# A change to a kernel

A Trainium2 kernel in raw Bass. Each change is traced through the code before it is run; then its result is given, and at the end why.

## The inputs

From the reference program:

~~~python
D_MODEL = 1024
BATCH = 1
SEQ = 512
DEPTH = 2
NORM_EPS = 1e-6
N_BUCKETS = 32
MAX_DISTANCE = 128
N_ATTN_HEADS = 8
SSM_HEADS = 8
SSM_HEAD_DIM = 64
SSM_D_INNER = SSM_HEADS * SSM_HEAD_DIM
SSM_GROUPS = 2
SSM_STATE = 128
SSM_CONV = 4
SSM_CHUNK = 128
SSM_CONV_CH = SSM_D_INNER + 2 * SSM_GROUPS * SSM_STATE
DSA_HEADS = N_ATTN_HEADS
DSA_HEAD_DIM = 64
IDX_HEADS = 4
IDX_DIM = 64
DSA_TOPK = 256
DSA_Q_BLOCK = 128
EVEN_SPLITS = (SSM_D_INNER, SSM_CONV_CH, SSM_HEADS, DSA_HEADS * DSA_HEAD_DIM, DSA_HEAD_DIM, DSA_HEAD_DIM, IDX_HEADS * IDX_DIM, IDX_DIM, IDX_HEADS)
EVEN_COLS = sum(EVEN_SPLITS)
EVEN_MIX = SSM_D_INNER + DSA_HEADS * DSA_HEAD_DIM
NSA_HEADS = N_ATTN_HEADS
NSA_KV_GROUPS = 2
NSA_HEAD_DIM = 128
NSA_KV_DIM = NSA_KV_GROUPS * NSA_HEAD_DIM
CMP_BLOCK = 32
CMP_STRIDE = 16
SEL_BLOCK = 64
SEL_TOPN = 16
WINDOW = 512
NSA_Q_BLOCK = 32
ODD_SPLITS = (NSA_HEADS * NSA_HEAD_DIM,) + (NSA_KV_DIM,) * 6 + (3 * NSA_HEADS,)
ODD_COLS = sum(ODD_SPLITS)
~~~

The reference program's inputs, by name, type and shape:

~~~text
x: float32 [1, 512, 1024]
rel_bias: float32 [32, 8]
attn_norm: float32 [2, 1024]
ffn_norm: float32 [2, 1024]
even_w_in: float32 [1, 1024, 2508]
even_conv_w: float32 [1, 4, 1024]
even_conv_b: float32 [1, 1024]
even_dt_bias: float32 [1, 8]
even_a_log: float32 [1, 8]
even_d_skip: float32 [1, 8]
even_ssm_norm: float32 [1, 512]
even_q_norm: float32 [1, 64]
even_k_norm: float32 [1, 64]
even_w_out: float32 [1, 1024, 1024]
odd_w_in: float32 [1, 1024, 2584]
odd_q_norm: float32 [1, 128]
odd_kc_norm: float32 [1, 128]
odd_ks_norm: float32 [1, 128]
odd_kw_norm: float32 [1, 128]
odd_cmp_pos_k: float32 [1, 32, 128]
odd_cmp_pos_v: float32 [1, 32, 128]
odd_cmp_k_w1: float32 [1, 4096, 128]
odd_cmp_k_w2: float32 [1, 128, 128]
odd_cmp_v_w1: float32 [1, 4096, 128]
odd_cmp_v_w2: float32 [1, 128, 128]
odd_w_out: float32 [1, 1024, 1024]
moe_router_group: float32 [2, 1024, 4]
moe_router_expert: float32 [2, 4, 1024, 8]
moe_w_gate: float32 [2, 32, 1024, 512]
moe_w_up: float32 [2, 32, 1024, 512]
moe_w_down: float32 [2, 32, 512, 1024]
~~~

## The kernel

This version passes the check below. Parts that the changes do not touch are left out, as marked.

~~~python
from contextlib import ExitStack, contextmanager
import numpy as np
import concourse.bass as bass
from concourse import mybir
F32 = mybir.dt.float32
BF16 = mybir.dt.bfloat16
I32 = mybir.dt.int32
ALU = mybir.AluOpType
ACT = mybir.ActivationFunctionType
AX = mybir.AxisListType
P = 128
SEQ, DM = 512, 1024
NT = SEQ // P
KD = DM // P
EPS = 1e-6
NEG = -1e30
CLAMP = 1e20
TAKEN = -3e38
NB, HEADS = 32, 8
BIAS_W = 2 * SEQ
TW = SEQ + P * (NT - 1)
SH, SD, SN, SG = 8, 64, 128, 2
DI = SH * SD
# ... lines 24 to 27 left out
IH, ID = 4, 64
# ... lines 29 to 40 left out
OG, OD = 2, 128
HPG = HEADS // OG
CB, CS = 32, 16
NC = (SEQ - CB) // CS + 1
OKV = OG * OD
C_OK = HEADS * OD
# ... lines 47 to 50 left out
NE = MG * EPG
FF = 512
NA = 2 * SEQ
CAP = 64
# ... lines 55 to 60 left out
EW = 2 * KD * FF + (FF // P) * DM
RING = 3
# ... lines 63 to 67 left out
O_ROWS = O_HT + KD * SEQ
ARENA = O_ROWS + NT * DM
# ... lines 70 to 87 left out
        self.eng, self.sem, self.n, self.term = eng, sem, 0, None
# ... lines 89 to 122 left out
    def sb(self, name, shape, dt=F32):
        return self.ctx.enter_context(self.nc.sbuf_tensor(name, shape, dt))
# ... lines 125 to 129 left out
def bcast_rows(ap, n, parts=P):
    return bass.AP(ap.tensor, ap.offset, [[0, parts], [1, n]])
def split(ap, *dims):
    names = "abcd"[:len(dims)]
    return ap.rearrange(f"p ({' '.join(names)}) -> p {' '.join(names)}", **dict(zip(names, dims)))
def build(nc, ins, out):
    ctx = ExitStack()
    with ctx:
        ctx.enter_context(nc.allow_non_contiguous_dma(reason="small parameters, channels onto partitions"))
        env = Env(nc, ctx)
        sb, S = env.sb, env.s
        dram = lambda name, shape: nc.dram_tensor(name, shape, F32, kind="Internal").ap()
        arena = sb("arena", [P, ARENA])
        bank = [ctx.enter_context(nc.psum_tensor(f"bank{n}", [P, 512], F32)) for n in range(8)]
        def at(off, *dims):
            n = int(np.prod(dims))
            return split(arena[:, off:off + n], *dims) if len(dims) > 1 else arena[:, off:off + n]
        bias_row_d = dram("bias_row_d", [HEADS, BIAS_W])
        y_d = [dram(f"y_d{n}", [2 * NA, 512]) for n in range(2)]
        ident = sb("ident", [P, P])
# ... lines 150 to 161 left out
        y_row = sb("y_row", [P, 2, NT])
# ... lines 163 to 168 stand in the diff
            return ap.bitcast(BF16)
        HB = DM // 2
        spare = [at(O_HT + n * HB, HB) for n in range(8)]
        parts = [[half_of(spare[n]) for n in range(4)],
# ... lines 173 to 176 left out
        gcol = sb("gcol", [P, KD])
        ss1 = sb("ss1", [P, NT])
        router_w = [sb(f"router_w{n}", [P, KD, NR]) for n in range(2)]
# ... lines 180 to 200 stand in the diff
            pool.wait_ge(S("m_rw"), past("m_rw") + 16 * 6 * (L + 1))
            nc.gpsimd.tensor_tensor(router_w[L][:], router_w[L][:], gcol[:].unsqueeze(2).broadcast_to((P, KD, NR)),
                                    ALU.mult).then_inc(S("m_rws"), 1)
            for i in range(NT):
                pool.wait_ge(S("mix_sq"), NT * (2 * L + 1) + i + 1)
# ... lines 206 to 253 stand in the diff
                self.weigh, self.finish, self.order = weigh, finish, order
                self.NB = len(branches(*order[0]))
                self.seq, self.tail = list(turns.get(-1, [])), turns["tail"]
# ... lines 257 to 283 left out
                eng.wait_ge(self.sem(f"copied_{u['copy']}"), u["copied"])
# ... lines 285 to 292 left out
            def mixed(self, eng, i):
                for u in self.all:
                    if "src" in u and u["tile"] == i:
# ... lines 296 to 307 left out
            def turn(self, pe, u):
# ... lines 309 to 316 left out
                else:
                    self.finished(pe, u["needs"])
                    if u["ready"]:
                        pe.wait_ge(*u["ready"])
                    for k in range(4):
                        mm = nc.tensor.transpose(b[:, k * P:(k + 1) * P], u["src"][:, k * P:(k + 1) * P], ident[:])
                mm.then_inc(self.sem("tr"), 1)
            def values(self, pe, u):
                self.copied(pe, u)
                if u["b"] == 0:
# ... lines 327 to 332 stand in the diff
            def pe(self, pe):
# ... lines 334 to 345 left out
            def copy_out(self, eng, u):
                eng.wait_ge(self.sem("tr"), u["n"] + 1)
                b = bank[2 + u["n"] % 2]
                if "m" in u:
                    if u["a"] - 2 >= self.base["a"]:
                        eng.wait_ge(self.sem("pv"), u["a"] - 1)
                    w, nk = min(P, u["L"]), len(self.tiles(u))
                    d, s_ = self.pT[0:w, u["a"] % 2, 0:nk, :], split(b[0:w, 0:nk * P], nk, P)
                else:
                    d, s_ = u["dst"], split(b[:, :], 4, P)
                ins_ = nc.scalar.activation(d, s_, ACT.Copy) if u["copy"] == "act" else nc.vector.tensor_copy(d, s_)
                ins_.then_inc(self.sem(f"copied_{u['copy']}"), 1)
            def act(self, act):
                for t in range(len(self.all) + 2):
                    if t >= 2 and self.all[t - 2]["copy"] == "act":
                        self.copy_out(act, self.all[t - 2])
                    if t < len(self.seq) and "m" in self.seq[t]:
# ... lines 363 to 367 left out
                        nc.scalar.activation(p, p, ACT.Exp, bias=self.negm[:, u["a"] % 4:u["a"] % 4 + 1], scale=-1.0,
                                             accum_out=self.sums[:, u["m"] % 4, u["b"]:u["b"] + 1]).then_inc(self.sem("ex"), 1)
            def dve(self, dve, link):
                N = len(self.seq)
                for t in range(N + 5):
                    if t < N and "m" in self.seq[t]:
# ... lines 374 to 378 left out
                        ins_ = nc.vector.tensor_tensor_reduce(
                            out=self.p[:, u["a"] % 4, 0:L], in0=score_bank[u["a"] % 4][:, 0:L], in1=u["bias"],
                            scale=-1.0, scalar=3e38, op0=ALU.add, op1=ALU.min, accum_out=negm)
                        if u.get("clamp"):
                            link(ins_)
                            ins_ = nc.vector.tensor_scalar(negm, negm, CLAMP, None, ALU.min)
# ... lines 385 to 473 left out
        def outproj_act(act, tag, L):
            nt = f"m{L}n"
# ... lines 476 to 482 stand in the diff
                nc.scalar.activation(parts[0][i], rows[:, i, :], ACT.Copy).then_inc(S("m_hi"), 1)
            for n, i in enumerate(TILES):
                squares(0, i, n)
# ... lines 486 to 496 stand in the diff
            for half in range(2):
                for i in range(NT):
                    n = half * NT + i
                    dve.wait_ge(S(f"{tag}_mm"), past(f"{tag}_mm") + n + 1)
                    xs = xt[:, i if half else TILES[i], half * 512:(half + 1) * 512]
# ... lines 502 to 511 stand in the diff
            ks = (slice(0, 2) if act else slice(2, 4)) if n == MIX_LAST else slice(0, 4)
            d = mT[:, 4 * half + ks.start:4 * half + ks.stop, i * P:(i + 1) * P]
            b = split(mix_turn_bank(n, ks.start)[:, :], 4, P)[:, ks, :]
            ins_ = nc.scalar.activation(d, b, ACT.Copy) if act else nc.vector.tensor_copy(d, b)
            ins_.then_inc(S("mix_out0" if act else "mix_out1"), 1)
        def rest_part(dve, L, i):
            dve.wait_ge(S("m_hi"), NT * L + i + 1)
            nc.vector.tensor_tensor(rows[:, i, :], rows[:, i, :], parts[0][i], ALU.subtract).then_inc(S("m_rest"), 1)
# ... lines 520 to 532 stand in the diff
        xtok = at(e0, NT, DI)
# ... lines 534 to 566 left out
        rows_m = at(O_ROWS, 2, NT, DI)
        mixT = at(2 * EW, KD, SEQ)
# ... lines 569 to 586 left out
        def load_chunk(sp, c, chunks, src, bufs, tag, done_jobs):
            nbuf = len(bufs)
            if c >= nbuf:
                sp.wait_ge(S(f"{tag}_mm"), past(f"{tag}_mm") + done_jobs[c - nbuf])
            off = 0
            for c0, n in chunks[c]:
                sp.dma_start(bufs[c % nbuf][:, :, off:off + n],
                             src[:, c0:c0 + n].rearrange("(k p) c -> p k c", p=P)).then_inc(S(f"{tag}_w{c}"), 16)
# ... lines 595 to 602 stand in the diff
                             w_in[:, c0:c0 + n].rearrange("(k p) c -> p k c", p=P)).then_inc(S("ep_wkv"), 16)
            sp.wait_ge(S("relb_ones"), 1)
            sp.dma_start(relb[0:NB, :], ins["rel_bias"]).then_inc(S("table_in"), 16)
            sp.dma_start(table[0:NB + 1, :], ins["bucket_table"]).then_inc(S("table_in"), 16)
            load_chunk(sp, 1, EV_CHUNKS, w_in, ew, "ep", CHUNK_JOBS)
            sp.dma_start(conv_b[:], ins["even_conv_b"][0].rearrange("(c p) -> p c", p=P)).then_inc(S("par_in"), 16)
            for k in range(TAPS):
                sp.dma_start(conv_w[:, k, :],
                             ins["even_conv_w"][0, k].rearrange("(c p) -> p c", p=P)).then_inc(S("par_in"), 16)
# ... lines 612 to 624 left out
            sp.dma_start(ssm_gain, bcast_rows(ins["even_ssm_norm"][0], DI)).then_inc(S("ssm_gain_in"), 16)
            sp.wait_ge(S("ep_mm"), J_END)
            sp.dma_start(e_wo[0], ins["even_w_out"][0, :, 0:512].rearrange("(k p) c -> p k c", p=P)).then_inc(S("eo_w0"), 16)
            sp.wait_ge(S("ssm_row"), NT)
            sp.dma_start(e_wo[1], ins["even_w_out"][0, :, 512:1024].rearrange("(k p) c -> p k c", p=P)).then_inc(S("eo_w1"), 16)
        def load_bias(sp, done):
            src = bass.AP(bias_row_d.tensor, 0, [[1, P], [BIAS_W, HEADS], [1, TW]])
# ... lines 632 to 638 stand in the diff
                    pe.wait_ge(S("ep_ev"), n - 3)
                for mm_args in mms:
                    for k in range(KD):
# ... lines 642 to 798 left out
        def softplus(act):
            act.wait_ge(S("dt_abs"), 1)
            nc.scalar.activation(dt_e[:], dt_e[:], ACT.Exp, scale=-1.0).then_inc(S("dt_exp"), 1)
            nc.scalar.activation(a_log[:], a_log[:], ACT.Exp).then_inc(S("a_exp"), 1)
# ... lines 803 to 811 stand in the diff
                                     ACT.Copy).then_inc(S("brow"), 1)
            def ev(n, dst, src, scale=1.0):
# ... lines 814 to 818 left out
            for j in range(2):
                n = J_KV + j
                ev(n, kvd[:, 2 * j:2 * j + 2, :], split(bank[n % 4][:, 0:2 * TOK], 2, TOK)).then_inc(S("ep_ev"), 1)
            turned(act, "n0")
            def score_relus(i):
                for h in range(IH):
# ... lines 825 to 828 left out
                    nc.scalar.activation(relu[:, u % 4, 0:L], bank[4 + u % 4][:, 0:L], ACT.Relu,
                                         scale=float(ID * IH) ** -0.5).then_inc(S("ix_relu"), 1)
            act.wait_ge(S("pads"), 1)
            for c in range(CT):
# ... lines 833 to 842 left out
                for k in range(TAPS):
                    nc.scalar.activation(tap[c % 2][:, k - 1, :] if k else xbcS[:, c, :], xbcT[:, c, k:k + SEQ], ACT.Copy,
                                         scale=conv_w[:, k, c:c + 1]).then_inc(S("taps"), 1)
# ... lines 846 to 867 left out
            def decays(i):
                if i >= 2:
                    act.wait_ge(S("yd_mm"), i - 1)
                for g in range(SG):
                    act.wait_ge(S("abc_mm"), 2 * i + g + 1)
                    for h in range(4):
                        hh = 4 * g + h
                        ins_ = nc.scalar.activation(seg[i % 2][:, g, h, :], bank[6 + g][:, h * P:(h + 1) * P], ACT.Relu,
# ... lines 876 to 906 left out
        def even_pool(pool):
# ... lines 908 to 912 left out
            g_ = nc.gpsimd
# ... lines 914 to 934 left out
            g_.tensor_copy(identb[:], ident[:]).then_inc(S("consts"), 1)
# ... lines 936 to 941 left out
            for c in range(CT):
                pool.wait_ge(S("taps"), TAPS * (c + 1))
                for k in range(1, TAPS):
                    ins_ = g_.tensor_tensor(xbcS[:, c, :], xbcS[:, c, :], tap[c % 2][:, k - 1, :], ALU.add)
# ... lines 946 to 950 left out
            def head_norm(n, sums):
# ... lines 952 to 955 left out
                g_.tensor_tensor(sums, sums, half, ALU.pow).then_inc(S("ssq_rstd"), 1)
            head_norm(0, ssq[:, :, HEADS:])
            for i in range(NT):
                head_norm(i + 1, ssq[:, i:i + 1, 0:HEADS])
                pool.wait_ge(S("y_sq"), 2 * i + 2)
                g_.tensor_scalar(ssg[:], ssg[:], 1.0 / (DI // SG), EPS, ALU.mult, ALU.add).then_inc(S("y_ms"), 1)
                pool.wait_ge(S("y_ms"), i + 1)
                g_.tensor_tensor(ssg[:], ssg[:], nhalf[:, 0:2], ALU.pow).then_inc(S("y_rstd"), 1)
            even_att.pool(pool)
        def heads_bc(ap, w):
# ... lines 966 to 974 stand in the diff
            link(v_.tensor_scalar(dt_e[:], dt[:], -1.0, None, ALU.mult))
            v_.tensor_tensor(dt_e[:], dt_e[:], dt[:], ALU.max).then_inc(S("dt_abs"), 1)
            for u, (i, h) in enumerate(SC):
# ... lines 978 to 1018 left out
            def ssm_row(i):
                dve.wait_ge(S("y_rstd"), i + 1)
                for g in range(SG):
                    cs = slice(g * 256, (g + 1) * 256)
                    ins_ = v_.scalar_tensor_tensor(rows_m[:, 0, i, cs], y_t[:, cs], ssg[:, g:g + 1], ssm_gain[:, cs],
# ... lines 1024 to 1086 left out
        def mix_turn(tile, half, src, dst, needs, copy, ready=None):
            return dict(tile=tile, src=src, dst=dst[:, 4 * half:4 * half + 4, tile * P:(tile + 1) * P], needs=needs, copy=copy,
                        ready=ready)
        def even_branches(i, j):
            L, units = (i + 1) * P, []
            for q in range(2):
                r = slice(q * HD, (q + 1) * HD)
                units.append(dict(L=L, D=HD, paired=True, q=eqT[r, j, i * P:(i + 1) * P], k=k2[r, 0:L], bias=tile_bias(2 * j + q, i),
                                  v=lambda kt: kvd[:, kt, O_V:O_V + HD], copy=("act", "dve")[q]))
# ... lines 1096 to 1108 stand in the diff
        O_KROWS = o0
        krows = at(o0, 2, NT, OKV); o0 += 2 * NT * OKV
        ojunk = at(o0, OKV)
# ... lines 1112 to 1116 left out
        blk = [at(o0 + q * OG * CB * NC, CB, OG * NC) for q in range(2)]
        o_work = o0
        o0 += 2 * OG * CB * NC
# ... lines 1120 to 1126 stand in the diff
        cw1 = [at(0, CB, OD), at(HEADS * TW, CB, OD)]
        o_wo = [hT, ow[0]]
        o_mixT = at(O_OW + KD * 512, KD, SEQ)
# ... lines 1130 to 1137 left out
        w_odd = ins["odd_w_in"][0]
        OD_CHUNKS = [[(C_OK, 512)], [(C_OK + 512, 256), (C_OK + 1024, 256)], [(C_OK + 768, 256), (C_OK + 1280, 256)],
                     [(C_GL, 3 * HEADS)], [(0, 512)], [(512, 512)]]
        K_C, K_K, K_V, K_G, K_Q, K_END = 0, 4, 8, 12, 13, 21
        OD_JOBS = [K_K, K_V, K_G, K_Q, K_Q + 4, K_END]
        def odd_sp(sp):
# ... lines 1144 to 1148 left out
            for n, name in enumerate(("odd_cmp_pos_k", "odd_cmp_pos_v")):
                sp.dma_start(posT[:, n, :], ins[name][0].rearrange("r d -> d r")).then_inc(S("opar_in"), 16)
            for n, name in enumerate(("odd_cmp_k_w2", "odd_cmp_v_w2")):
                sp.dma_start(cw2[:, n, :], ins[name][0]).then_inc(S("opar_in"), 16)
# ... lines 1153 to 1157 left out
            sp.dma_start(o_wo[1], ins["odd_w_out"][0, :, 512:1024].rearrange("(k p) c -> p k c", p=P)).then_inc(S("oo_w1"), 16)
            sp.wait_ge(S("op_mm"), past("op_mm") + K_END)
# ... lines 1160 to 1169 stand in the diff
                    pe.wait_ge(S("op_ev"), past("op_ev") + n - 3)
                for o, lhs, rhs in runs:
                    for k in range(KD):
# ... lines 1173 to 1239 left out
            pe.wait_ge(S("kcT"), past("kcT") + 1)
            pe.wait_ge(S("oq_out"), past("oq_out") + 2 * NT)
# ... lines 1242 to 1250 stand in the diff
            for j in range(4):
                ev(K_C + j, cT[:, j // 2, j % 2, :], bank[j][:, :])
            for dst, first in ((krows, K_K), (vv, K_V)):
                for i in range(NT):
                    ev(first + i, dst[:, :, i, :], split(bank[(first + i) % 4][:, :], 2, OKV))
            for q in range(2):
                act.wait_ge(S("c_hid"), past("c_hid") + q + 1)
                nc.scalar.activation(hidT_c[:, q, :], bank[6 + q][:, 0:OG * NC], ACT.Silu).then_inc(S("hid_c"), 1)
# ... lines 1259 to 1266 left out
            for i in range(NT):
                for q in range(2):
                    act.wait_ge(S("ok_turned"), past("ok_turned") + 2 * i + q + 1)
                    nc.scalar.activation(kT[:, q, :, i * P:(i + 1) * P], split(bank[4 + q][:, 0:2 * P], OG, P), ACT.Copy,
                                         scale=qk_gain[:, 1 + q:2 + q]).then_inc(S("ok_out"), 1)
            act.wait_ge(S("gl_sum"), 1)
            nc.scalar.activation(gl[:], gl[:], ACT.Exp, scale=-1.0).then_inc(S("gl_exp"), 1)
# ... lines 1274 to 1280 stand in the diff
            act.wait_ge(S("qscale"), past("qscale") + 1)
            for half in range(2):
                for i in range(NT):
                    n = NT * half + i
                    act.wait_ge(S("oq_turned"), past("oq_turned") + n + 1)
                    nc.scalar.activation(oqT[:, 4 * half:4 * half + 4, i * P:(i + 1) * P], split(bank[2 + n % 2][:, :], 4, P),
                                         ACT.Copy, scale=qk_gain[:, 0:1]).then_inc(S("oq_out"), 1)
            odd_att.act(act)
            outproj_act(act, "oo", 1)
# ... lines 1290 to 1295 stand in the diff
                pool.wait_ge(S("oss"), past("oss") + done)
                o = oss[:, :, cols]
                g_.tensor_scalar(o, o, 1.0 / OD, EPS, ALU.mult, ALU.add).then_inc(S("oss_ms"), 1)
                pool.wait_ge(S("oss_ms"), past("oss_ms") + n)
                g_.tensor_tensor(o, o, split(nhalf[:, 0:4 * NT], NT, 4), ALU.pow).then_inc(S("oss_rstd"), 1)
# ... lines 1301 to 1303 left out
            g_.tensor_scalar(kc_ss[:], kc_ss[:], 1.0 / OD, EPS, ALU.mult, ALU.add).then_inc(S("kc_ms"), 1)
            pool.wait_ge(S("kc_ms"), past("kc_ms") + 1)
            g_.tensor_tensor(kc_ss[:], kc_ss[:], nhalf[0:NC, 0:OG], ALU.pow).then_inc(S("kc_rstd"), 1)
            head_rstd(3, 3 * NT, slice(4, 8))
            pool.wait_ge(S("gates"), 1)
# ... lines 1309 to 1315 stand in the diff
                    k_ = krows[:, q, i, :]
                    link(v_.tensor_tensor(ojunk, k_, k_, ALU.mult))
                    ins_ = v_.tensor_reduce(oss[:, i, HEADS + 2 * q:HEADS + 2 * q + 2], split(ojunk, OG, OD), AX.X, ALU.add)
                    if q == 0:
                        link(ins_)
                    else:
                        ins_.then_inc(S("oss"), 1)
                        dve.wait_ge(S("oss"), past("oss") + i + 1)
            dve.wait_ge(S("opar_in"), past("opar_in") + 16 * 8)
            for q in range(2):
                for g in range(OG):
                    src = cT[:, q, g, :]
# ... lines 1328 to 1373 left out
        def odd_finish(a, dve, link, u):
            y, c_, b_ = rows[:, u["i"], u["j"] * OD:(u["j"] + 1) * OD], a.coef[:, u["m"] % 4, :], bank[4 + u["m"] % 2]
            link(nc.vector.tensor_scalar(y, b_[:, 0:OD], c_[:, 0:1], None, ALU.mult))
            link(nc.vector.scalar_tensor_tensor(y, b_[:, OD:2 * OD], c_[:, 1:2], y, ALU.mult, ALU.add))
            return nc.vector.scalar_tensor_tensor(y, b_[:, 2 * OD:3 * OD], c_[:, 2:3], y, ALU.mult, ALU.add)
# ... lines 1379 to 1398 stand in the diff
        more_i = sb("more_i", [P, 1 + NX], I32)
# ... lines 1400 to 1414 left out
        wd = [at(u * EW + 2 * KD * FF, FF // P, DM) for u in range(RING)]
# ... lines 1416 to 1442 left out
        def one_half(sp, t, layer, e, u, n, h):
            src = ins[("moe_w_gate", "moe_w_up")[n]][layer, bass.ds(e, 1), h * 512:(h + 1) * 512].rearrange("e (p j) f -> p e (j f)", j=4)
# ... lines 1445 to 1448 left out
        def down_weights(sp, t, layer, e, u):
            src = ins["moe_w_down"][layer, bass.ds(e, 1)].rearrange("e (h p j) d -> p (e h) (j d)", h=2, j=2)
# ... lines 1451 to 1560 left out
        def per_expert(eng, L, body, first=None):
# ... lines 1562 to 1567 left out
            with eng.Fori(1, TRIPS) as it:
                for u in range(RING):
                    one(it * RING + u, it, u, 2)
            for u in range(NE - RING * TRIPS):
                one(RING * TRIPS + u, TRIPS, u, NE - 1 - RING * TRIPS - u)
# ... lines 1573 to 1579 stand in the diff
            with eng.If(n > 0):
# ... lines 1581 to 1592 left out
            with eng.Else():
                if none:
                    none()
# ... lines 1596 to 1604 stand in the diff
            sp.dma_start(gcol[:], ins["ffn_norm"][L].rearrange("(k p) -> p k", p=P)).then_inc(S(f"{t}_rw"), 16)
            sp.dma_start(router_w[L][:, :, 0:MG], ins["moe_router_group"][L].rearrange("(k p) g -> p k g", p=P)).then_inc(S(f"{t}_rw"), 16)
            for g in range(MG):
                sp.dma_start(router_w[L][:, :, MG + g * EPG:MG + (g + 1) * EPG],
                             ins["moe_router_expert"][L, g].rearrange("(k p) e -> p k e", p=P)).then_inc(S(f"{t}_rw"), 16)
# ... lines 1610 to 1612 left out
            sp.wait_ge(S(f"{mixed}_add"), past(f"{mixed}_add") + 2 * NT)
# ... lines 1614 to 1638 left out
            def body(j):
                sp.wait_ge(S(f"{x}_step"), j * X_STEPS + 1)
                e = sp.value_load(more_i[0:1, bass.ds(j + 1, 1)], min_val=0, max_val=NE - 1)
# ... lines 1642 to 1649 stand in the diff
            if L == 0:
                pe.sem_inc(S(f"{t}_dn"), 1)
                pe.sem_inc(S(f"{t}_hturn"), 1)
                pe.sem_inc(S(f"{t}_xturn"), 1)
# ... lines 1654 to 1662 left out
            pe.wait_ge(S(f"{t}_ones"), L * NE + 1)
# ... lines 1664 to 1675 stand in the diff
            def slot_names():
# ... lines 1677 to 1754 left out
        def moe_pool(pool, L):
# ... lines 1756 to 1763 left out
            def more(j):
# ... lines 1765 to 1767 left out
                pool.wait_ge(S(f"{x}_yout"), 16 * (j + 1))
                pool.sem_inc(S(f"{x}_step"), 1)
            further(pool, t, L, more)
        def moe_dve(dve, L, link):
            t, x = "m", f"mx{L}"
            v_ = nc.vector
            if L == 0:
                dve.sem_inc(S(f"{t}_hid"), 1)
                dve.sem_inc(S(f"{t}_hT"), 1)
            dve.wait_ge(S("norm_rstd"), NT * (NORM[f"m{L}n"] + 1))
            dve.wait_ge(S("m_rmm"), past("m_rmm") + L + 1)
            link(v_.tensor_tensor(lgt, split(bank[3][:, 0:NT * NR], NT, NR), rstd[:].unsqueeze(2).broadcast_to((P, NT, NR)), ALU.mult))
            gl_, el_ = lgt[:, :, 0:MG], lgt[:, :, MG:].rearrange("p i (g e) -> p i g e", g=MG)
            def bc(ap, n):
                return ap.unsqueeze(2).broadcast_to((P, NT, n))
# ... lines 1783 to 1797 left out
            by_group = oh_g.unsqueeze(3).broadcast_to((P, NT, MG, EPG))
            link(v_.tensor_tensor(es, oh_e[:, 0], oh_e[:, 1], ALU.add))
# ... lines 1800 to 1806 stand in the diff
            rest_part(dve, L, NT - 1)
            link.loose(v_.tensor_tensor(small[:, 0:4, :].rearrange("p g i -> p i g"), gl_, bc(small[:, 4, :], MG), ALU.subtract))
            link(v_.tensor_tensor(small[:, 8, :], small[:, 6, :], small[:, 5, :], ALU.subtract))
# ... lines 1810 to 1818 stand in the diff
            link(v_.tensor_reduce(xn.unsqueeze(2), cmp_, AX.X, ALU.add))
# ... lines 1820 to 1838 left out
            for r in range(2):
                ins_ = v_.tensor_tensor(is_slot[:, :, r, :], pos.unsqueeze(2).broadcast_to((P, 2 * NT, CAP)),
# ... lines 1841 to 1864 left out
            def more(j):
# ... lines 1866 to 1880 left out
                nc.vector.tensor_copy(hidT, split(bank[2][:, 0:2 * P], 2, P)).then_inc(S(f"{x}_step"), 1)
            further(dve, t, L, more)
            for i in range(NT):
                dve.wait_ge(S(f"{t}_yin{i}"), 16 * (L + 1))
                for k in range(2):
# ... lines 1886 to 1902 stand in the diff
            sp.wait_ge(S("out"), 16 * NT)
        @block.tensor
        def _(pe):
# ... lines 1906 to 1910 left out
        def _(act):
# ... lines 1912 to 1916 left out
        def _(pool):
# ... lines 1918 to 1922 left out
        def _(dve):
# ... lines 1924 to 1947 left out
~~~

## The check

Each version is built for the chip and then run in the instruction-level simulator with its race detector on. The run must end, and the outputs must be finite and agree with the reference within bounds. A version can fail by a data race, a semaphore race, a deadlock, NaN or inf, wrong values, a read of memory that it has not written, or a refusal by the build. The simulator fills memory that was never written with NaN and refuses most reads of bytes that still belong to an earlier tile. The race detector takes semaphore waits and drains, with what follows from them, as order. Queue order serves between TensorE's matmuls and transposes, except in the row-tile case below; on another engine it does not order a compute instruction's write after an earlier compute instruction's read, whatever the distance. It also counts as data races, when nothing orders them, two engines on one PSUM bank and 32-partition quadrant, reads included; two matmuls from different row tiles of one tiling mode into one bank and quadrant; and two Pool instructions in which different Q7 cores both read or both write the same 16 partitions, the cores being counted from each operand's start partition. A wait on an engine's compute instruction covers its earlier compute instructions. Most reads of SBUF or PSUM bytes last written under another tensor's name are refused, padding included.

## Change 1, to the kernel above

~~~diff
--- before.py
+++ after.py
@@ -163,6 +163,8 @@
         half_row = sb("half_row", [P, 1])
         slot_row = sb("slot_row", [P, NE + 1], I32)
         gain = sb("gain", [P, DM])
+        acol = sb("acol", [P, 2, KD])
+        diag = split(gain[:, 0:2 * P], 2, P)
         ss = sb("ss", [P, NT])
         rstd = sb("rstd", [P, NT])
         def half_of(ap):
@@ -180,21 +182,20 @@
         xt = at(O_X, NT, DM)
         hT = at(O_HT, KD, SEQ)
         rows = at(O_ROWS, NT, DM)
-        NORM = {"n0": 0, "m0n": 1, "n2": 2, "m1n": 3}
-        TURN = {"n0": 0, "n2": 1}
+        ORDER = {"m0n": 1, "m1n": 3}
+        NORM = {"m0n": 0, "m1n": 1}
+        WHOLE = {"n0": 0, "n2": 1}
         def rows_ready(eng, tag, tiles):
             eng.wait_ge(S("norm_row"), NT * NORM[tag] + tiles)
-        def norm_act(act, tag, x_ready):
-            for i in range(NT):
-                x_ready(act, i)
-                nc.scalar.activation(rows[:, i, :], xt[:, i, :], ACT.Square,
-                                     accum_out=ss[:, i:i + 1]).then_inc(S("norm_sq"), 1)
+        def norm_square(act, i):
+            nc.scalar.activation(rows[:, i, :], xt[:, i, :], ACT.Square, scale=DM ** -0.5,
+                                 accum_out=ss[:, i:i + 1]).then_inc(S("norm_sq"), 1)
         def norm_pool(pool, tag):
             for i in range(NT):
-                n = NT * TURN[tag] + i + 1
+                n = NT * WHOLE[tag] + i + 1
                 pool.wait_ge(S("norm_sq"), n)
                 s_ = ss[:, i:i + 1]
-                nc.gpsimd.tensor_scalar(s_, s_, 1.0 / DM, EPS, ALU.mult, ALU.add).then_inc(S("norm_ms"), 1)
+                nc.gpsimd.tensor_scalar(s_, s_, EPS, None, ALU.add).then_inc(S("norm_ms"), 1)
                 pool.wait_ge(S("norm_ms"), n)
                 nc.gpsimd.tensor_tensor(rstd[:, i:i + 1], s_, nhalf[:, 0:1], ALU.pow).then_inc(S("norm_rstd"), 1)
         def mix_pool(pool, L):
@@ -206,48 +207,43 @@
                 s_, n = ss[:, i:i + 1], 2 * (NT * L + i)
                 nc.gpsimd.tensor_tensor(s_, s_, ss1[:, i:i + 1], ALU.add).then_inc(S("mix_ms"), 1)
                 pool.wait_ge(S("mix_ms"), n + 1)
-                nc.gpsimd.tensor_scalar(s_, s_, 1.0 / DM, EPS, ALU.mult, ALU.add).then_inc(S("mix_ms"), 1)
+                nc.gpsimd.tensor_scalar(s_, s_, EPS, None, ALU.add).then_inc(S("mix_ms"), 1)
                 pool.wait_ge(S("mix_ms"), n + 2)
                 nc.gpsimd.tensor_tensor(rstd[:, i:i + 1], s_, nhalf[:, 0:1], ALU.pow).then_inc(S("norm_rstd"), 1)
-                if i == 1:
-                    low_part(pool, nc.gpsimd, L, 0)
-            low_part(pool, nc.gpsimd, L, 1)
-            low_part(pool, nc.gpsimd, L, 2)
+        def norm_diag(act, tag, i):
+            act.wait_ge(S("norm_rstd"), NT * 2 * WHOLE[tag] + i + 1)
+            if i >= 2:
+                act.wait_ge(S("turned"), 2 * NT * WHOLE[tag] + 2 * (i - 1))
+            nc.scalar.activation(diag[:, i % 2], ident[:], ACT.Copy, scale=rstd[:, i:i + 1]).then_inc(S("diag"), 1)
         def norm_row(dve, tag, i):
-            dve.wait_ge(S("norm_rstd"), NT * NORM[tag] + i + 1)
+            dve.wait_ge(S("norm_rstd"), NT * ORDER[tag] + i + 1)
             dve.wait_ge(S("gain_in"), 16 * (NORM[tag] + 1))
             nc.vector.scalar_tensor_tensor(rows[:, i, :], xt[:, i, :], rstd[:, i:i + 1], gain[:], ALU.mult,
                                            ALU.mult).then_inc(S("norm_row"), 1)
-        def norm_turns(dve, tag):
-            for i in range(NT):
-                turn_evac(dve, tag, hT, i, 1)
-        def turn_pe(pe, tag, src, ready, then=None):
-            for i in range(NT + 1):
-                if i == NT:
-                    if then:
-                        then(i - 1)
-                    break
-                ready(pe, i)
+        def turn_pe(pe, tag):
+            for i in range(NT):
+                pe.wait_ge(S("diag"), NT * WHOLE[tag] + i + 1)
                 for half in range(2):
-                    if i >= 2:
-                        pe.wait_ge(S(f"turn_out{half}"), NT * TURN[tag] + i - 1)
                     for k in range(4):
-                        mm = nc.tensor.transpose(bank[(2 * i + half) % 4][:, k * P:(k + 1) * P],
-                                                 src(i, 4 * half + k), ident[:])
+                        c = (4 * half + k) * P
+                        mm = nc.tensor.matmul(bank[2 * i + half][:, k * P:(k + 1) * P], xt[:, i, c:c + P], diag[:, i % 2],
+                                              start=True, stop=True)
                     mm.then_inc(S("turned"), 1)
-                if then and i >= 1:
-                    then(i - 1)
-        def turn_evac(eng, tag, dst, i, half):
-            eng.wait_ge(S("turned"), 2 * NT * TURN[tag] + 2 * i + half + 1)
-            d = dst[:, 4 * half:4 * half + 4, i * P:(i + 1) * P]
-            b = split(bank[(2 * i + half) % 4][:, :], 4, P)
-            ins_ = nc.vector.tensor_copy(d, b) if half else nc.scalar.activation(d, b, ACT.Copy)
+        def turn_evac(eng, tag, i, half, on_act=False):
+            eng.wait_ge(S("turned"), 2 * NT * WHOLE[tag] + 2 * i + half + 1)
+            d = hT[:, 4 * half:4 * half + 4, i * P:(i + 1) * P]
+            b = split(bank[2 * i + half][:, :], 4, P)
+            g = acol[:, WHOLE[tag], 4 * half:4 * half + 4]
+            if on_act:
+                for k in range(4):
+                    ins_ = nc.scalar.activation(d[:, k], b[:, k], ACT.Copy, scale=g[:, k:k + 1])
+            else:
+                ins_ = nc.vector.tensor_tensor(d, b, g.unsqueeze(2).broadcast_to((P, 4, P)), ALU.mult)
             ins_.then_inc(S(f"turn_out{half}"), 1)
         def turned(eng, tag):
-            eng.wait_ge(S("turn_out0"), NT * (TURN[tag] + 1))
-            eng.wait_ge(S("turn_out1"), NT * (TURN[tag] + 1))
-        TILE_PAIRS = ((0, NT - 1), tuple(range(1, NT - 1)))
-        TILES = [i for pair in TILE_PAIRS for i in pair]
+            eng.wait_ge(S("turn_out0"), NT * (WHOLE[tag] + 1))
+            eng.wait_ge(S("turn_out1"), NT * (WHOLE[tag] + 1))
+        TILES = tuple(range(NT))[::-1]
         score_bank = [bank[0], bank[1], bank[6], bank[7]]
         class Attention:
             def __init__(self, tag, order, branches, turns, work, weigh, finish, before=None):
@@ -327,6 +323,7 @@
                     self.finished(pe, u["m"] - 2)
                 D, nk = u["D"], len(self.tiles(u))
                 for kt, w in self.tiles(u):
+                    w = u.get("pad", w)
                     mm = nc.tensor.matmul(bank[4 + u["m"] % 2][:, u["b"] * D:(u["b"] + 1) * D],
                                           self.pT[0:w, u["a"] % 2, kt, :], u["v"](kt), start=(kt == 0), stop=(kt == nk - 1))
                 mm.then_inc(self.sem("pv"), 1)
@@ -476,7 +473,7 @@
             def squares(half, i, n):
                 act.wait_ge(S(f"{tag}_add"), past(f"{tag}_add") + n + 1)
                 cs = slice(half * 512, (half + 1) * 512)
-                nc.scalar.activation(rows[:, i, cs], xt[:, i, cs], ACT.Square,
+                nc.scalar.activation(rows[:, i, cs], xt[:, i, cs], ACT.Square, scale=DM ** -0.5,
                                      accum_out=(ss, ss1)[half][:, i:i + 1]).then_inc(S("mix_sq"), 1)
             def high_part(i):
                 rows_ready(act, nt, i + 1)
@@ -486,11 +483,12 @@
             for i in range(NT):
                 squares(1, i, NT + i)
                 mix_turn_out(act, True, L, 2 * i if i < NT - 1 else MIX_LAST)
-                if i >= 1:
+                if i in (1, 2):
                     middle_part(act, L, i - 1)
                 high_part(i)
                 if i == NT - 2:
                     mix_turn_out(act, True, L, 2 * (NT - 1))
+                    middle_part(act, L, i)
             middle_part(act, L, NT - 1)
         def outproj_dve(dve, tag, L):
             nt = f"m{L}n"
@@ -502,10 +500,15 @@
                     nc.vector.tensor_tensor(xs, xs, mix_bank(n)[:, :], ALU.add).then_inc(S(f"{tag}_add"), 1)
                     if half == 1:
                         mix_turn_out(dve, False, L, 2 * i + 1)
-                        if i >= 1:
+                        if i in (1, 2):
                             rest_part(dve, L, i - 1)
                         if i < NT - 1:
                             norm_row(dve, nt, i)
+                        if i in (1, 2):
+                            low_part(dve, L, i - 1)
+                        if i == NT - 2:
+                            rest_part(dve, L, i)
+                            low_part(dve, L, i)
         def mix_turn_out(eng, act, L, n):
             eng.wait_ge(S("mix_turned"), (2 * NT + 1) * L + n + 1 + (n == MIX_LAST and not act))
             i, half = MIX_TURNS[n]
@@ -520,13 +523,13 @@
         def middle_part(act, L, i):
             act.wait_ge(S("m_rest"), NT * L + i + 1)
             nc.scalar.activation(parts[1][i], rows[:, i, :], ACT.Copy).then_inc(S("m_mid"), 1)
-        def low_part(eng, e_, L, i):
-            eng.wait_ge(S("m_mid"), NT * L + i + 1)
+        def low_part(dve, L, i):
+            dve.wait_ge(S("m_mid"), NT * L + i + 1)
             if i in (1, 2):
-                eng.wait_ge(S("m_lo"), (NT - 1) * L + 1)
+                dve.wait_ge(S("m_lo"), NT * L + 1)
             if i == NT - 1:
-                eng.wait_ge(S("norm_row"), NT * (NORM[f"m{L}n"] + 1))
-            e_.tensor_tensor(parts[2][i], rows[:, i, :], parts[1][i], ALU.subtract).then_inc(S("m_lo" if i < NT - 1 else "m_lo3"), 1)
+                dve.wait_ge(S("norm_row"), NT * (NORM[f"m{L}n"] + 1))
+            nc.vector.tensor_tensor(parts[2][i], rows[:, i, :], parts[1][i], ALU.subtract).then_inc(S("m_lo"), 1)
         e0 = O_RING
         T = at(e0, HEADS, TW); e0 += HEADS * TW
         xbcT = at(e0, CT, SEQ + TAPS - 1)
@@ -595,8 +598,7 @@
                 off += n
         def even_sp(sp):
             for i in range(NT):
-                sp.dma_start(xt[:, i, :], ins["x"][0, i * P:(i + 1) * P, :]).then_inc(S("x_in"), 16)
-            sp.dma_start(gain[:], bcast_rows(ins["attn_norm"][0, :], DM)).then_inc(S("gain_in"), 16)
+                sp.dma_start(xt[:, i, :], ins["x"][0, i * P:(i + 1) * P, :]).then_inc(S(f"x_in{i}"), 16)
             load_chunk(sp, 0, EV_CHUNKS, w_in, ew, "ep", CHUNK_JOBS)
             for c0, at_, n in ((C_DT, W_TOK + O_DT, SH), (C_K, W_TOK + O_K, 2 * HD)):
                 sp.dma_start(ew[0][:, :, at_:at_ + n],
@@ -632,7 +634,7 @@
             sp.dma_start(T, src).then_inc(S(done), 16)
         def even_pe(pe):
             pe.wait_ge(S("consts"), 1)
-            turn_pe(pe, "n0", lambda i, k: rows[:, i, k * P:(k + 1) * P], lambda e, i: rows_ready(e, "n0", i + 1))
+            turn_pe(pe, "n0")
             turned(pe, "n0")
             def job(n, mms):
                 if n >= 4:
@@ -803,9 +805,15 @@
             act.wait_ge(S("dt_exp"), 1)
             nc.scalar.activation(dt_e[:], dt_e[:], ACT.Ln, bias=1.0).then_inc(S("dt_ln"), 1)
         def even_act(act):
-            norm_act(act, "n0", lambda e, i: e.wait_ge(S("x_in"), 16 * NT))
-            for i in range(NT):
-                turn_evac(act, "n0", hT, i, 0)
+            for n in range(2):
+                act.dma_start(acol[:, n, :], ins["attn_norm"][n].rearrange("(k p) -> p k", p=P)).then_inc(S("acol_in"), 16)
+            act.wait_ge(S("consts"), 1)
+            for i in range(NT):
+                act.wait_ge(S(f"x_in{i}"), 16)
+                norm_square(act, i)
+                if i >= 1:
+                    norm_diag(act, "n0", i - 1)
+            norm_diag(act, "n0", NT - 1)
             for half in range(2):
                 act.wait_ge(S("bias_mm"), half + 1)
                 nc.scalar.activation(brow[0:HEADS, half * 512:(half + 1) * 512], bank[4 + half][0:HEADS, :],
@@ -966,9 +974,10 @@
             return ap.unsqueeze(2).broadcast_to((P, ap.shape[1], w))
         def even_dve(dve, link):
             v_ = nc.vector
-            for i in range(NT):
-                norm_row(dve, "n0", i)
-            norm_turns(dve, "n0")
+            dve.wait_ge(S("acol_in"), 32)
+            for i in range(NT):
+                for half in range(2):
+                    turn_evac(dve, "n0", i, half)
             dve.wait_ge(S("ep_ev"), J_KV + 2)
             dve.wait_ge(S("par_in"), 16 * 12)
             link(v_.tensor_tensor(dt[:], kvd[:, :, O_DT:O_DT + SH], dt_bias[:].unsqueeze(1).broadcast_to((P, NT, SH)), ALU.add))
@@ -1096,13 +1105,13 @@
                 if i:
                     units[q]["mask"] = selm[:, i, 0:L]
             return units
-        E_ORDER = [(i, j) for pair in TILE_PAIRS for j in range(HEADS // 2) for i in pair]
+        E_ORDER = [(i, j) for i in TILES for j in range(HEADS // 2)]
         def even_turn(i, half):
-            return mix_turn(i, half, rows_m[:, half, i, :], mixT, len(E_ORDER) // 2 * (1 if i in TILE_PAIRS[0] else 2) - 1 if half else -1,
+            return mix_turn(i, half, rows_m[:, half, i, :], mixT, HEADS // 2 * (TILES.index(i) + 1) - 1 if half else -1,
                             ("act", "dve")[i % 2], None if half else (S("ssm_row"), NT))
         even_att = Attention("ea", E_ORDER, even_branches,
-                             {**{2 + i: [even_turn(i, 0)] for i in range(NT)}, 10: [even_turn(TILES[0], 1)], 11: [even_turn(TILES[1], 1)],
-                              "tail": [even_turn(i, 1) for i in TILES[2:]]},
+                             {**{1 + i: [even_turn(i, 0)] for i in range(NT)}, **{HEADS // 2 * n + 5: [even_turn(i, 1)] for n, i in enumerate(TILES[:-1])},
+                              "tail": [even_turn(TILES[-1], 1)]},
                              2 * EW + 2 * KD * 512, even_weigh, even_finish)
         o0 = HEADS * TW
         oqT = at(o0, HEADS, SEQ); o0 += HEADS * SEQ
@@ -1120,7 +1129,8 @@
         O_OW = 2 * EW
         cw2 = at(o0, 2, OD); o0 += 2 * OD
         kcT = at(o0, OG, NC); o0 += OG * NC
-        kc_rows, kc_sq, vc = (split(arena[0:NC, o0 + n * OG * OD:o0 + (n + 1) * OG * OD], OG, OD) for n in range(3))
+        kc_rows, kc_sq = (split(arena[0:NC, o0 + n * OG * OD:o0 + (n + 1) * OG * OD], OG, OD) for n in range(2))
+        vc = at(o0 + 2 * OG * OD, OG, OD)
         o0 += 3 * OG * OD
         assert o0 <= O_OW and 6 * SEQ <= 2 * OG * CB * NC
         ow = [at(O_OW + n * KD * 512, KD, 512) for n in range(3)]
@@ -1160,10 +1170,16 @@
             sp.dma_start(o_wo[0], ins["odd_w_out"][0, :, 0:512].rearrange("(k p) c -> p k c", p=P)).then_inc(S("oo_w0"), 16)
         def odd_early(sp):
             sp.wait_ge(S("m_dn"), RING * TRIPS + 1)
-            for c in range(3):
+            load_chunk(sp, 0, OD_CHUNKS, w_odd, ow, "op", OD_JOBS)
+        def odd_next(sp):
+            sp.wait_ge(S(f"m_yin{NT - 1}"), 16)
+            for c in range(1, 3):
                 load_chunk(sp, c, OD_CHUNKS, w_odd, ow, "op", OD_JOBS)
         def odd_pe(pe):
-            turn_pe(pe, "n2", lambda i, k: rows[:, i, k * P:(k + 1) * P], lambda e, i: rows_ready(e, "n2", i + 1))
+            pe.wait_ge(S("m_yin0"), 16)
+            for _ in range(3):
+                nc.tensor.matmul(bank[7][:, :], ident[:], wd[1][:, 0, 0:512], start=True, stop=True)
+            turn_pe(pe, "n2")
             turned(pe, "n2")
             def job(n, runs):
                 if n >= 4:
@@ -1242,9 +1258,11 @@
             odd_att.pe(pe)
             outproj_pe(pe, odd_att, "oo", o_mixT, o_wo, 1)
         def odd_act(act):
-            norm_act(act, "n2", lambda e, i: e.wait_ge(S("m_x"), 2 * i + 2))
-            for i in range(NT):
-                turn_evac(act, "n2", hT, i, 0)
+            for i in range(NT):
+                act.wait_ge(S("m_x"), 2 * i + 2)
+                norm_square(act, i)
+                norm_diag(act, "n2", i)
+            turn_evac(act, "n2", NT - 1, 0, True)
             def ev(n, dst, src):
                 act.wait_ge(S("op_mm"), past("op_mm") + n + 1)
                 nc.scalar.activation(dst, src, ACT.Copy).then_inc(S("op_ev"), 1)
@@ -1274,7 +1292,8 @@
             act.wait_ge(S("c_rows"), past("c_rows") + 1)
             nc.scalar.activation(kc_rows, split(bank[4][0:NC, 0:OG * OD], OG, OD), ACT.Copy).then_inc(S("kc_raw"), 1)
             act.wait_ge(S("c_rows"), past("c_rows") + 2)
-            nc.scalar.activation(vc, split(bank[5][0:NC, 0:OG * OD], OG, OD), ACT.Copy).then_inc(S("kc_raw"), 1)
+            act.wait_ge(S("vc_zero"), 1)
+            nc.scalar.activation(vc[0:NC], split(bank[5][0:NC, 0:OG * OD], OG, OD), ACT.Copy).then_inc(S("kc_raw"), 1)
             ev_queries(1)
             act.wait_ge(S("kc_turned"), past("kc_turned") + 1)
             nc.scalar.activation(kcT, split(bank[7][:, 0:OG * NC], OG, NC), ACT.Copy, scale=qk_gain[:, 3:4]).then_inc(S("kcT"), 1)
@@ -1290,6 +1309,7 @@
         def odd_pool(pool):
             g_ = nc.gpsimd
             norm_pool(pool, "n2")
+            g_.memset(vc, 0.0).then_inc(S("vc_zero"), 1)
             pool.wait_ge(S("opar_in"), past("opar_in") + 16 * 8)
             g_.tensor_scalar(qk_gain[:, 0:1], qk_gain[:, 0:1], OD ** -0.5, None, ALU.mult).then_inc(S("qscale"), 1)
             def head_rstd(n, done, cols):
@@ -1309,7 +1329,9 @@
             odd_att.pool(pool)
         def odd_dve(dve, link):
             v_ = nc.vector
-            norm_turns(dve, "n2")
+            for i in range(NT):
+                for half in range(2) if i < NT - 1 else (1,):
+                    turn_evac(dve, "n2", i, half)
             for i in range(NT):
                 dve.wait_ge(S("op_ev"), past("op_ev") + K_K + i + 1)
                 for q in range(2):
@@ -1379,20 +1401,20 @@
         def odd_branches(i, h):
             g, q = h // HPG, oqT[:, h, i * P:(i + 1) * P]
             u0, L = CB - 1, (i + 1) * P
-            units = [dict(L=NC, D=OD, clamp=i == 0, q=q, k=kcT[:, g, :], v=lambda kt: vc[:, g, :], copy="dve",
+            units = [dict(L=NC, D=OD, pad=P, clamp=i == 0, q=q, k=kcT[:, g, :], v=lambda kt: vc[:, g, :], copy="dve",
                           bias=T[:, h, ::-1][:, SEQ - P - i * P + u0:SEQ - P - i * P + u0 + CS * (NC - 1) + 1:CS])]
             for w in range(2):
                 units.append(dict(L=L, D=OD, q=q, k=kT[:, w, g, 0:L], bias=tile_bias(h, i), copy="act",
                                   v=lambda kt, w=w: vv[:, w, kt, g * OD:(g + 1) * OD]))
             return units
-        O_ORDER = [(i, h) for pair in TILE_PAIRS for h in range(HEADS) for i in pair]
+        O_ORDER = [(i, h) for i in TILES for h in range(HEADS)]
         def odd_turn(i, half):
             return mix_turn(i, half, rows[:, i, half * 512:(half + 1) * 512], o_mixT,
-                            HEADS * (0 if i in TILE_PAIRS[0] else 2) + HEADS * (1 + half) - 1, ("act", "dve")[half])
+                            HEADS * TILES.index(i) + HEADS // 2 * (1 + half) - 1, ("act", "dve")[half])
         odd_att = Attention("oa", O_ORDER, odd_branches,
-                            {**{18 + n: [odd_turn(TILES[n // 2], n % 2)] for n in range(4)},
-                             26: [odd_turn(TILES[2], 0)], 27: [odd_turn(TILES[3], 0)],
-                             "tail": [odd_turn(i, 1) for i in TILES[2:]]},
+                            {**{HEADS * n + 5: [odd_turn(i, 0)] for n, i in enumerate(TILES)},
+                             **{HEADS * n + 9: [odd_turn(i, 1)] for n, i in enumerate(TILES[:-1])},
+                             "tail": [odd_turn(TILES[-1], 1)]},
                             o_work, odd_weigh, odd_finish, before=even_att)
         weight = sb("weight", [P, 2, NT])
         r_rows = sb("r_rows", [P, 5 * NE])
@@ -1573,7 +1595,7 @@
         def uses(u):
             return TRIPS + (1 if u < NE - RING * TRIPS else 0)
         def fence(eng, t, L):
-            eng.wait_ge(S(f"{t}_yfree"), NE * (L + 1) + RING)
+            eng.wait_ge(S(f"{t}_yout"), 16 * NE * (L + 1))
         def further(eng, t, layer, body, first=None, last=None, none=None):
             eng.wait_ge(S("m_routed"), past("m_routed") + layer + 1)
             n = eng.value_load(more_i[0:1, 0:1], min_val=0, max_val=NX)
@@ -1596,9 +1618,10 @@
                 else:
                     eng.nop()
             eng.nop()
-        def moe_sp(sp, L, mixed, prev_norm, att):
+        def moe_sp(sp, L, mixed, att):
             t, x = "m", f"mx{L}"
-            rows_ready(sp, prev_norm, NT)
+            if L:
+                sp.wait_ge(S(f"{t}_xturn"), NE + 1)
             sp.dma_start(gain[:], bcast_rows(ins["ffn_norm"][L, :], DM)).then_inc(S("gain_in"), 16)
             if L:
                 sp.wait_ge(S("m_rws"), L)
@@ -1642,8 +1665,7 @@
                 weights(sp, x, L, e, 0)
             further(sp, t, L, body, last=lambda n: wait_apart(sp, (S(f"{x}_step"), n * X_STEPS + 1)))
             if L == 0:
-                sp.wait_ge(S(f"{t}_xturn"), NE + 1)
-                sp.dma_start(gain[:], bcast_rows(ins["attn_norm"][1, :], DM)).then_inc(S("gain_in"), 16)
+                odd_next(sp)
         def moe_pe(pe, L):
             t, x = "m", f"mx{L}"
             pe.sem_inc(S(f"{x}_step"), 1)
@@ -1664,12 +1686,8 @@
             pe.wait_ge(S(f"{t}_rows"), L * NE + 1)
             for part in range(3):
                 for i in range(NT):
-                    if part < 2:
-                        pe.wait_ge(S(("m_hi", "m_mid")[part]), NT * L + i + 1)
-                    elif i < NT - 1:
-                        pe.wait_ge(S("m_lo"), (NT - 1) * L + i + 1)
-                    else:
-                        pe.wait_ge(S("m_lo3"), L + 1)
+                    if i >= NT - 2:
+                        pe.wait_ge(S(("m_hi", "m_mid", "m_lo")[part]), NT * L + i + 1)
                     mm = pick_tile(part, i)
             mm.then_inc(S(f"{t}_picked"), 1)
             x_turn(pe, t, L * NE)
@@ -1800,7 +1818,7 @@
             v_.tensor_tensor(oh_sum.rearrange("p i (g e) -> p i g e", g=MG), by_group, by_expert(es), ALU.mult).then_inc(S(f"{t}_oh"), 1)
             norm_row(dve, f"m{L}n", NT - 1)
             dve.wait_ge(S(f"{t}_oh"), past("m_oh") + L + 1)
-            dve.wait_ge(S("m_lo"), (NT - 1) * L + 2)
+            dve.wait_ge(S("m_lo"), NT * L + 2)
             dve.wait_ge(S(f"{t}_cnt"), past("m_cnt") + L + 1)
             link(v_.scalar_tensor_tensor(place, oh_sum, -float(AWAY), split(bank[5][:, 0:NT * NE], NT, NE), ALU.mult, ALU.add))
             ones_for(dve, t, L * NE, 0)
@@ -1810,9 +1828,8 @@
             dve.sem_inc(S(f"{t}_d"), 1)
             for k in range(2):
                 link.loose(v_.tensor_tensor(oh[:, k].rearrange("p i (g e) -> p i g e", g=MG), by_group, by_expert(oh_e[:, k]), ALU.mult))
-            low_part(dve, nc.vector, L, NT - 1)
-            dve.wait_ge(S("m_lo"), (NT - 1) * (L + 1))
-            dve.wait_ge(S("m_lo3"), L + 1)
+            low_part(dve, L, NT - 1)
+            dve.wait_ge(S("m_lo"), NT * (L + 1))
             link.loose(v_.memset(onesr, 1.0))
             link(v_.tensor_copy(load, bank[6][:, 0:NE]))
             link(v_.tensor_tensor(cmp_, load.unsqueeze(2).broadcast_to((P, NE, MORE)), more_at[:].unsqueeze(1).broadcast_to((P, NE, MORE)), ALU.is_gt))
@@ -1886,17 +1903,13 @@
                     v_.scalar_tensor_tensor(xt[:, i, :], y_rows[:, k, i, :], weight[:, k, i:i + 1], xt[:, i, :],
                                             ALU.mult, ALU.add).then_inc(S(f"{t}_x"), 1)
                     dve.wait_ge(S(f"{t}_x"), 2 * NT * L + 2 * i + k + 1)
-                if L == 0 and i >= 1:
-                    norm_row(dve, "n2", i - 1)
-            if L == 0:
-                norm_row(dve, "n2", NT - 1)
         block = ctx.enter_context(nc.Block())
         @block.sync
         def _(sp):
             even_sp(sp)
-            moe_sp(sp, 0, "eo", "n0", even_att)
+            moe_sp(sp, 0, "eo", even_att)
             odd_sp(sp)
-            moe_sp(sp, 1, "oo", "n2", odd_att)
+            moe_sp(sp, 1, "oo", odd_att)
             for i in range(NT):
                 sp.wait_ge(S("m_x"), 2 * NT + 2 * i + 2)
                 sp.dma_start(out[0, i * P:(i + 1) * P, :], xt[:, i, :]).then_inc(S("out"), 16)
~~~

### Trace

1. Hunk list.
- `acol` is new; `diag` aliases columns 0 to 255 of `gain`.
- `NORM` becomes m0n 0, m1n 1. `ORDER` is m0n 1, m1n 3. `WHOLE` replaces `TURN`.
- `norm_square` scales by DM^-0.5, and Pool then only adds EPS.
- `norm_diag`, `turn_pe` and `turn_evac`: a matmul of `xt` against a diagonal, into banks 0 to 7.
- `low_part` moves from Pool to DVE, on one semaphore `m_lo`; `m_lo3` goes.
- `TILES` becomes 3,2,1,0. The attention orders and turns follow, with `pad` for `vc`.
- `x_in{i}` is one semaphore per tile, `acol_in` is new, and the early `gain` loads go.
- `vc` becomes 128 rows with a Pool memset (`vc_zero`).
- `odd_early` is split with `odd_next`, and three matmuls into bank 7 are added.
- `fence` waits `m_yout`. `moe_sp` loses its `prev_norm` wait. The pick waits shrink. The n2 row norms leave `moe_dve`.

2. Can the `gain` DMA of layer 0 overwrite `diag` while PE reads it? `moe_sp` now has no wait of its own at L=0, but `even_sp` earlier has `sp.wait_ge(S("ep_mm"), J_END)`. Those jobs follow `turn_pe` and `turned` on PE, so PE's reads are complete. At L=1, `odd_sp` holds `sp.wait_ge(S("op_mm"), past("op_mm") + K_END)`, likewise after the n2 turns. In the other direction, ACT writes `diag` for n2 after `m_x` 2, which DVE raises after its `norm_row` reads of `gain`. Ordered.

3. `gain_in` counts: two loads remain. `norm_row` waits 16*(NORM+1), which is 16 for m0n and 32 for m1n. This agrees with the new `NORM`.

4. `norm_row` semaphore: it is incremented four times per layer, only for m0n and m1n. `rows_ready` waits 4*NORM+tiles, so 0+ and 4+. `low_part` at i=3 waits 4*(NORM+1), which is 4 and 8. Consistent.

5. `norm_rstd` semaphore: Pool still raises it in all four norms, n0 to 4, m0n to 8, n2 to 12, m1n to 16. `norm_diag` waits 8*WHOLE+i+1, so 1 to 4 and 9 to 12, which is right. `norm_row` waits 4*ORDER+i+1, so 5 to 8 and 13 to 16, also right. The remaining reader is in `moe_dve`, outside every hunk: `dve.wait_ge(S("norm_rstd"), NT * (NORM[f"m{L}n"] + 1))`. With the old `NORM` it waited 8 and 16; with the new one it waits 4 and 8. The next line but one reads `rstd[:].unsqueeze(2).broadcast_to((P, NT, NR))`, all four columns.

6. Does anything else order column 3 of `rstd` before that read? For L=0 the writer is Pool's last `tensor_tensor(rstd[:, i:i + 1], ...)` at i=3, increment 8. DVE's last earlier wait on the semaphore is `norm_row` for i=2, since `if i < NT - 1` skips tile 3. That gives 7. The tile 3 `norm_row` stands later, after `m_oh` is raised. So DVE has seen 7 of 8.

7. The other wait before the read is `m_rmm`, the router matmul. The visible chain behind it is the x turns, `mix_turn_out` on ACT and DVE, and router weights scaled under `m_rws`. ACT runs `squares(1, 3)` and then `mix_turn_out(... MIX_LAST)`, and only afterwards `high_part(3)`. Nothing there waits for Pool's three tile 3 operations, since the logits are divided by the norm afterwards through this very `rstd` factor. `m_rws` comes before the loop over i in `mix_pool`, so it does not cover increment 8. PE's waits ahead of `m_rmm` are left out. The printed data flow gives them no need of `rstd`.

8. The same at L=1: DVE has seen 12+3=15 through `norm_row`, and the wait for 8 adds nothing. Pool's increment 16 is unordered with the read. `mix_sq` for tile 3 starts Pool's add, EPS and pow, while PE's last turn and router matmul run beside them. If the read comes early it sees the previous norm's column 3, so wrong routing weights could follow as well; the missing order itself is the earlier event.

9. Remaining: the n0 and n2 turns. `turned` rises by one per half; `norm_diag` at i=2 waits 2*(i-1)=2 and at i=3 waits 4, so the slot's former tile is consumed. Eight banks serve eight halves, so no reuse occurs within a norm. In n2, `turn_out0` gets three from DVE and one from ACT, waited as the full 4 above the base. `acol_in` 32 is awaited by DVE in `even_dve`. ACT's own n2 read of `acol` follows `turned` values that depend on much later work; DVE's wait reaches ACT through later DVE semaphores.

10. Could the moved `low_part` deadlock? DVE i=1: `rest_part(0)`, `norm_row(1)`, `low_part(0)` needs `m_mid` 1; ACT i=1 runs `middle_part(0)` on `m_rest` 1. DVE i=2: `low_part(1)` needs `m_mid` 2, from ACT i=2, then `rest_part(2)` and `low_part(2)`; ACT gives `high_part(2)`, turn 6, `middle_part(2)`. Turn 6 is half 1 of tile 2, already added, and DVE evacuated turn 5 before. The circle does not close on printed lines.

11. `vc` padding: units with `pad` read 128 rows of `pT`; `copy_out` takes w=min(P, u["L"])=124? NC is (512-32)/16+1=31, so 31 rows are written. Rows 31 to 127 of that `pT` slot come from other units if an earlier one filled kt 0. The `m` order and `pT` slot parity over earlier units decide this, with `before=even_att` and the start lines left out. It stays a lesser doubt, as `vc`'s zero rows cancel finite stale values.

12. Bank 7 matmuls read `wd[1]` at arena columns 20480 to 20991, below `O_OW`=24576, after `m_yin0`. The start of `vc` depends on omitted lines, so its memset against this read cannot be settled.

13. Weighing: steps 5 to 8 give a Pool write and a DVE read of `rstd[:, 3]` with no printed order, in both layers, and the detector goes by order rather than timing. Steps 11 and 12 are only possible. The forecast is a data race on `rstd` in `moe_dve`.

Verdict before the run: it fails with a data race (chance of passing: 10 in 100).

### Result

The version failed with a data race.

~~~text
RaceCondition: Single-core race (core 0)
READ(rstd) without proper synchronization with prior op WRITE(rstd) which is Pool instruction #107, but this READ is only synchronized with Pool instructions through #104.
Prior Instruction I-6065 :  PL TensorTensor wait:S[mix_ms]>=8 out=[dt.float32@rstd_set+3:[[4, 128], [1, 1]]] in=[dt.float32@ss_set+3:[[4, 128], [1, 1]], dt.float32@nhalf_set:[[36, 128], [1, 1]]] op=AluOpType.pow  update:S[norm_rstd]++1
Current Instruction I-7477 : DVE TensorTensor wait:S[bias_mm]>=3 out=[dt.float32@arena_set+35840:[[49152, 128], [1, 144]]] in=[dt.float32@bank3_set:[[512, 128], [1, 144]], dt.float32@rstd_set:[[4, 128], [1, 4], [0, 36]]] op=AluOpType.mult  update:S[dve_chain]++1
~~~

## Trying a fix

Step 5 found it, and step 6 gives the numbers: Pool #105 to #107 are tile 3's add, EPS and pow (`mix_ms` 8, L=0), while #104 is tile 2's pow, seen through `norm_row`. The `moe_dve` wait needs `ORDER`; `gain_in` and `norm_row` counts rightly keep `NORM`.

~~~diff
--- before.py
+++ after.py
@@ -1793,5 +1793,5 @@
                 dve.sem_inc(S(f"{t}_hid"), 1)
                 dve.sem_inc(S(f"{t}_hT"), 1)
-            dve.wait_ge(S("norm_rstd"), NT * (NORM[f"m{L}n"] + 1))
+            dve.wait_ge(S("norm_rstd"), NT * (ORDER[f"m{L}n"] + 1))
             dve.wait_ge(S("m_rmm"), past("m_rmm") + L + 1)
             link(v_.tensor_tensor(lgt, split(bank[3][:, 0:NT * NR], NT, NR), rstd[:].unsqueeze(2).broadcast_to((P, NT, NR)), ALU.mult))
~~~

With `ORDER` the wait asks for 8 and 16, the increments of tile 3's pow in the two layers, so all four `rstd` columns precede the read. Pool reaches both counts without the router logits, so no deadlock is added. The remaining risk is a fault hidden until now, such as stale rows under `pad` in `pT` or the `vc` memset of steps 11 and 12, which rest on left-out lines. A pass is likely. Chance of passing: 83 in 100.

The patched version passed the check.

The pass confirms that the two waits at 8 and 16 close the race in both layers; the patched version was not run on a chip. The patch cures the fault by restoring the count that the read needs. It gives up no part of the change. The run does not test the other hunks one by one. The order of the `vc` memset after the bank 7 matmuls does not rest on left-out lines, as the try says: printed waits give it, as shown below.

## Why change 1 failed

The deciding rule is that a read of what another engine writes must come after a wait that covers that write, directly or through other waits. The check reports by this rule, and the Trainium skill's architecture page states that the engines run in parallel and synchronise only through semaphores. Before the change `NORM` values 1 and 3 protected the read. On a chip the engines are equally unsynchronised, so a stale column could give wrong routing weights; not run.

The trace in hindsight. The forecast was right, by the real cause, found in steps 5 and 6. One slip: step 11 writes "=124?"; NC is (512-32)/16+1 = 31, which the same step then gives. Step 12 is also wrong that the memset against the `wd[1]` read cannot be settled: wherever `vc` starts, Pool's `norm_pool` waits `norm_sq` 8, which ACT raises after `norm_diag` for tile 2 has waited `turned` 10, and PE raises that after the three bank 7 matmuls, so the two are ordered.

Step 7 rested on PE waits left out, an inference the message confirms. Step 10 guessed at the unprinted `MIX_TURNS`. Step 11 left the `pT` padding open; the patched version keeps it and passes, which settles it for the simulator only. Step 8's L=1 case was not reached by the failing run, which stopped at L=0; the same patched line covers it.

To carry over. When a change renumbers a table that wait thresholds are computed from, recompute every remaining use of it, including uses outside the diff, against the increments that the semaphore in that wait receives after the change. Here `norm_row` and `gain_in` lost increments and `norm_rstd` did not.
